# A change to a kernel

A Trainium2 kernel in raw Bass. Each change is traced through the code before it is run; then its result is given, and at the end why.

## The inputs

From the reference program:

~~~python
D_MODEL = 2048
BATCH = 1
SEQ = 256
DEPTH = 1
DEC_BATCH = 8
DEC_SEQ = 8
PAST_LEN = 2048
PAGE_SIZE = 128
MIX = D_MODEL
HEAD_DIM = 64
ATT_WIDTH = MIX // 2
N_HEADS = ATT_WIDTH // HEAD_DIM
SSM_WIDTH = MIX // 4
SSM_GROUP = 16
N_SSM_GROUPS = SSM_WIDTH // SSM_GROUP
SSM_STATE = 64
CONV_CH = MIX // 4
CONV_K = 3
ATT_PATTERNS = ((128, 1), (512, 4), (2048, 16))
ATT_SPAN = 128
ATT_BLOCK = 128
ATT_MAX_WINDOW = 2048
D_FF = -(-8 * D_MODEL // (3 * 256)) * 256
IN_COLS = 3 * ATT_WIDTH + SSM_WIDTH + 3 * CONV_CH
SPLITS = (ATT_WIDTH, 2 * ATT_WIDTH, 3 * ATT_WIDTH, 3 * ATT_WIDTH + SSM_WIDTH,
          3 * ATT_WIDTH + SSM_WIDTH + CONV_CH, 3 * ATT_WIDTH + SSM_WIDTH + 2 * CONV_CH)
DT_MIN = 0.001
DT_MAX = 0.1
RMS_EPS = 1e-6
NEG = -1e30
kernel_name = 'hymba_s5_shortconv_dilated_swa_step'
~~~

The reference program's inputs, by name, type and shape:

~~~text
x_prompt: float32 [1, 256, 2048]
x_sample: float32 [8, 8, 2048]
cache_kv: float32 [1, 8, 2048, 2, 16, 64]
state_conv: float32 [1, 8, 2, 512]
state_ssm_re: float32 [1, 8, 32, 64]
state_ssm_im: float32 [1, 8, 32, 64]
g_mix_norm: float32 [1, 2048]
w_in: float32 [1, 2048, 5120]
ssm_a_re: float32 [1, 32, 64]
ssm_a_im: float32 [1, 32, 64]
ssm_log_dt: float32 [1, 32]
ssm_b_re: float32 [1, 32, 64, 16]
ssm_b_im: float32 [1, 32, 64, 16]
ssm_c_re: float32 [1, 32, 16, 64]
ssm_c_im: float32 [1, 32, 16, 64]
ssm_d: float32 [1, 32, 16]
ssm_w_glu: float32 [1, 512, 512]
ssm_b_glu: float32 [1, 512]
conv_w: float32 [1, 3, 512]
g_out: float32 [1, 2048]
w_out: float32 [1, 2048, 2048]
g_ffn_norm: float32 [1, 2048]
w_gate: float32 [1, 2048, 5632]
w_up: float32 [1, 2048, 5632]
w_down: float32 [1, 5632, 2048]
g_final: float32 [2048]
~~~

## The kernel

This version passes the check below. Parts that the changes do not touch are left out, as marked.

~~~python
import math
from contextlib import ExitStack
import concourse.bass as bass
import numpy as np
from concourse import mybir
ALU = mybir.AluOpType
ACT = mybir.ActivationFunctionType
AX = mybir.AxisListType
F32 = mybir.dt.float32
F32R = mybir.dt.float32r
I32 = mybir.dt.int32
ds = bass.ds
P = 128
D_MODEL, SEQ, DEC_BATCH, DEC_SEQ, PAST_LEN = 2048, 256, 8, 8, 2048
NT = SEQ + DEC_BATCH * DEC_SEQ
KT = D_MODEL // P
N_HEADS, HEAD_DIM = 16, 64
ATT_WIDTH = N_HEADS * HEAD_DIM
SSM_WIDTH = CONV_CH = 512
SSM_GROUP, SSM_STATE = 16, 64
N_GROUPS = SSM_WIDTH // SSM_GROUP
ST = N_GROUPS * SSM_STATE // P
# ... lines 23 to 30 left out
ZH, ZGB, ZGC, ZU, ZQ, ZK, ZV = 0, 4, 8, 12, 16, 24, 32
NF = 8
# ... lines 33 to 37 left out
KEY_TILES = (KEYS_OLD + 512) // P
NKEYS = KEY_TILES * P + DEC_BATCH * DEC_SEQ
KU = 2 * P
KN = KEY_TILES * P // KU
# ... lines 42 to 46 left out
N_IN = IN_COLS // 512 * U_IN
# ... lines 48 to 52 left out
BT_SLOT, VN_SLOT = 18, 56
LATE_SLOTS = (58, 60)
LATE = len(LATE_SLOTS)
SCAN0, SCAN_SLOTS = 24, 42
PROMPT0 = 67
# ... lines 58 to 64 stand in the diff
    return np.where(count > 0, np.log(np.maximum(count, 1)) / SCALE, NEG).astype(np.float32)
def cache_positions():
# ... lines 67 to 86 left out
V_ARE, V_AIM, V_DT = 84, 100, 116
V_END = 132
class Steps:
# ... lines 90 to 93 left out
    def __call__(self, ins, wait=True):
        ins.then_inc(self.sem, 1)
        self.done += 1
        if wait:
# ... lines 98 to 104 left out
def build(nc, a, o):
    with ExitStack() as ctx:
# ... lines 107 to 109 left out
        class Region:
            def __init__(self, start, end):
                self.pos, self.end = start, end
            def take(self, name, shape, dt=F32):
                t = at(name, shape, dt, self.pos)
                self.pos += (4 * int(np.prod(shape[1:])) + 31) // 32 * 32
                assert self.pos <= self.end, (name, self.pos, self.end)
                return t
# ... lines 118 to 132 left out
        decay = keep.take("decay", [P, ST])
# ... lines 134 to 136 left out
        x1 = at("x1", [P, KT, NT], F32, X0)
        scan_place = Region(X0, X0 + 20480)
# ... lines 139 to 145 stand in the diff
        ysig = at("ysig", [P, NC, NT], F32, X0 + 4 * TILE)
        sqs = at("sqs", [P, NC, NT], F32, X0 + 4 * TILE)
# ... lines 148 to 150 left out
        vs = prompt_place.take("vs", [P, 2, P])
# ... lines 152 to 164 left out
        osb_late = at("osb_late", [P, LATE, 2 * P], F32, H0 + ZH * TILE)
# ... lines 166 to 168 left out
        base1 = powers_place.take("base1", [P, 2, ST, TB])
        base16 = powers_place.take("base16", [P, 2, ST, TB + 1])
# ... lines 171 to 178 left out
        qst = upper.take("qst", [P, 2, NF, 32])
        mask = upper.take("mask", [P, 3 * KU])
        mask_new = upper.take("mask_new", [P, (2 * DEC_BATCH - 1) * DEC_SEQ])
        vn = upper.take("vn", [P, ATT_WIDTH])
        osb = upper.take("osb", [P, 2 * P])
        static = upper.pos
        bt = upper.take("bt", [P, 2, NC, P])
        cmat = upper.take("cmat", [P, 2, ST, 32])
        ho = upper.take("ho", [P, 2, ST, STEP1])
# ... lines 188 to 192 left out
        btmp = early.take("btmp", [P, 4, ST, 32])
        params = Region(early.end, early.end + 4 * NKEYS)
        par = params.take("par", [P, 15 + 1, ST])
        pari = params.take("pari", [P, ST], I32)
        h0 = params.take("h0", [P, 2, ST, DEC_BATCH])
        ptmp_made = params.take("ptmp_made", [P, 2, SEQ])
        bmat = at("bmat", [P, 2, ST, 32], F32, params.end)
# ... lines 200 to 205 left out
        ps = ctx.enter_context(nc.psum_tensor("ps", [P, 8, 512], F32))
# ... lines 207 to 209 left out
        w_hi w_lo unit_done bank_done z_done x_done free0 free1 x_att
        den_ready den_turned sin_ready sin_done bt_ready bt_done bt_moved c_ready early_done keep_ready
# ... lines 212 to 218 stand in the diff
        names += [f"x_in{i}" for i in range(U_IN)] + [f"x_back{i}" for i in range(4)]
        names += [f"raw_in{i}" for i in range(RAW)] + [f"k_in{i}" for i in range(2)]
        names += [f"v_in{i}" for i in range(VS)]
        S = {n: ctx.enter_context(nc.semaphore(n)) for n in names}
# ... lines 223 to 226 left out
        rstd4 = rstd[:].rearrange("p (a n) -> p a n", a=1).to_broadcast([P, 4, NT])
# ... lines 228 to 244 left out
            return j == n - 1
        def scan_parts(s):
# ... lines 247 to 252 stand in the diff
            r, odd = divmod(s - PROMPT0, 2)
            return [r] if 0 <= r < NF and odd == step else []
        GLU0 = PROMPT0 + 5
        def fills(s):
            middle, end = [], []
# ... lines 258 to 282 stand in the diff
            for b in batches(s, 6):
                end.append((7, ("pt", b, 2)))
                end.append((4, ("av", b)))
            for b in batches(s, 5):
                end += [(6, ("pt", b, 0)), (7, ("pt", b, 1))]
# ... lines 288 to 293 stand in the diff
                if s == LATE_SLOTS[b] + 1:
                    end.append((7, ("turn", b)))
            return middle, end
        TURNS = sorted(range(DEC_BATCH), key=lambda b: LATE_SLOTS[b] + 1.5 if b < LATE else START_OF[b] + 11)
# ... lines 298 to 304 stand in the diff
                    "po": lambda: ("po_moved", key[1] + 1),
                    "glu": lambda: ("glu_sig", key[1] + 1),
                    "sum": lambda: ("var_ready", key[1] + 1),
                    "bt": lambda: ("bt_moved", key[1] + 1),
                    "vn": lambda: ("vn_moved", key[1] + 1),
                    "av": lambda: ("o_scaled", key[1] + 1),
                    "turn": lambda: ("o_moved", 4 * (TURNS.index(key[1]) + 1)),
                    "pt": lambda: ("pt_moved", 4 * key[1] + (key[2] + 1 if key[2] < 2 else 4)),
                    "score": lambda: ("s_masked", 6 * key[1] + (key[2] + 1 if key[2] < 4 else 6)),
                    "late": lambda: ("late_added", key[1] + 1)}[kind]()
        BEFORE, bank_last = {}, {}
        for s in range(SLOTS):
            for part in fills(s):
                for bank, key in part:
                    BEFORE[bank, key] = released(bank_last[bank]) if bank in bank_last else ("z_done", 8)
                    bank_last[bank] = key
        block = ctx.enter_context(nc.Block())
        @block.sync
        def _(sy):
# ... lines 324 to 339 left out
            def at_slot(s):
# ... lines 341 to 356 left out
                if s == 56:
# ... lines 358 to 364 stand in the diff
                    sy.wait_ge(S["state_done"], ST)
                    sy.dma_start(wglu[:], a["w_glu"]).then_inc(S["glu_in"], 16)
                    sy.dma_start(o["state"], ho[:]).then_inc(S["state_stored"], 16)
                if s == N_IN:
                    sy.wait_ge(S["m_ready"], NC)
# ... lines 370 to 376 stand in the diff
                        sy.dma_start(x1[:, 4 * c:4 * c + 4, :], a["xt"][:, 4 * c:4 * c + 4, :]).then_inc(S[f"x_back{c}"], 16)
# ... lines 378 to 389 left out
            key_slot = [START_OF[n // KN] + n % KN for n in range(DEC_BATCH * KN)]
            value_slot = [START_OF[n // KEY_TILES] + 6 + n % KEY_TILES // 2 for n in range(DEC_BATCH * KEY_TILES)]
            for s in range(SLOTS + 20):
# ... lines 393 to 396 left out
                for n in range(DEC_BATCH * KN):
# ... lines 398 to 423 left out
        def _(act):
# ... lines 425 to 431 left out
            def gained_high(first, c, n=4):
                for i in range(n * c, n * c + n):
                    act.activation(xh[:, i, :], x1[:, i, :], ACT.Copy, scale=vec[:, first + i:first + i + 1]).then_inc(S["m_hi"], 1)
# ... lines 435 to 437 left out
            def high(u):
                act.wait_ge(RAW_IN[u % RAW], 16 * (u // RAW + 1))
                act.wait_ge(S["unit_done"], u + 1)
                act.activation(whi[:, u % SPL, :], raw[:, u % RAW, :], ACT.Copy).then_inc(S["w_hi"], 1)
            def mixed_high(first, tile):
                for c in range(NC):
                    act.wait_ge(S["m_ready"], (0 if first == ZU else NC) + c + 1)
                    act.activation(xh[:, tile + c, :], z[:, first + c, :], ACT.Copy).then_inc(S["m_hi"], 1)
            def queries(b):
                if b >= 2:
                    act.wait_ge(S["k_used"], KN * (b - 1))
                if b == 0:
                    act.wait_ge(S["q_zero"], 1)
                    act.wait_ge(S["z_done"], 12)
                for e in range(2):
                    h = slice(64 * e, 64 * e + 64)
                    for i in range(2):
                        act.activation(qst[h, b % 2, i:NF:2, 16 * i + 8 * e:16 * i + 8 * e + 8],
                                       z[h, ZQ + i:ZQ + NF:2, SEQ + 8 * b:SEQ + 8 * b + 8], ACT.Copy).then_inc(S["q_ready"], 1)
# ... lines 457 to 459 left out
            def probabilities(b, g):
# ... lines 461 to 466 left out
                if g == 2:
                    act.activation(ptk_late[b][0:64, :] if b < LATE else ptk[0:64, KEY_TILES, :], ps[0:64, bank, 256:384], ACT.Copy).then_inc(S["pt_moved"], 1)
            def scale_output(b):
# ... lines 470 to 473 left out
                act.activation(osb_late[:, b, :] if b < LATE else osb[:], ps[:, 4, 0:2 * P], ACT.Copy, scale=rsum[:, 1, b:b + 1]).then_inc(S["o_scaled"], 1)
            def move_output(b):
                act.wait_ge(S["o_turned"], TURNS.index(b) + 1)
                bank = 7 if b < LATE else 4
                for e in range(2):
                    for i in range(2):
                        src = ps[64 * e:64 * e + 64, bank, P * i:P * i + P].rearrange("p (c n) -> p c n", n=32)
                        act.activation(z[64 * e:64 * e + 64, ZQ + i:ZQ + NF:2, SEQ + 8 * b:SEQ + 8 * b + 8],
                                       src[:, :, 16 * i + 8 * e:16 * i + 8 * e + 8], ACT.Copy).then_inc(S["o_moved"], 1)
# ... lines 483 to 489 left out
            def prompt_probabilities(r):
                for e in range(2):
                    act.wait_ge(S["ppt_done"], 2 * r + e + 1)
                    if r:
                        act.wait_ge(S["po_done"], r)
                    act.activation(ptp[:, e], ps[:, 6 + e, 0:3 * P], ACT.Copy).then_inc(S["ppt_moved"], 1)
            def att_high(i):
                if i == 0:
                    act.wait_ge(S["po_moved"], NF)
# ... lines 499 to 501 left out
                act.activation(ah[:, i, 0:SEQ], z[:, ZQ + i, 0:SEQ], ACT.Copy, scale=vec[:, gain:gain + 1]).then_inc(S["a_hi"], 1)
            act.wait_ge(S["vec_in"], 16)
            act.activation(rtmp[:, 0:1], vec[:, 0:1], ACT.Copy)
# ... lines 505 to 509 left out
            for s in range(SLOTS):
                if s + 3 < U_IN:
                    x_high(s + 3)
                if s == GLU0 - 1:
                    act.wait_ge(S["y_acc"], NC)
                    for c in range(NC):
                        act.activation(z[:, ZU + c, :], z[:, ZU + c, :], ACT.Gelu_apprx_tanh).then_inc(S["y_glu"], 1)
                if GLU0 <= s < GLU0 + NC:
                    c = s - GLU0
                    act.wait_ge(S["glu_done"], c + 1)
                    act.activation(ysig[:, c, :], ps[:, 5, 0:NT], ACT.Sigmoid, bias=vec[:, V_GLU + c:V_GLU + c + 1]) \
# ... lines 521 to 528 stand in the diff
                high(s + 2)
                if 1 <= s <= 4:
# ... lines 531 to 534 left out
                if s == 7:
                    act.wait_ge(S["sin_ready"], 2)
                    act.activation(par[:, 14:16, :], par[:, 12:14, :], ACT.Sin).then_inc(S["sin_done"], 1)
                if s == SUM_SSM - 1:
                    act.wait_ge(S["y_gated"], NC)
# ... lines 540 to 545 left out
                if ATT0 <= s < ATT0 + 2 * NC:
                    att_high(s - ATT0)
# ... lines 548 to 565 stand in the diff
                for b in batches(s, 6):
                    probabilities(b, 2)
# ... lines 568 to 579 stand in the diff
                    scale_output(b)
                for b in batches(s, -1):
                    queries(b)
                for b in batches(s, 4):
# ... lines 584 to 596 left out
            def split(which, it, j):
# ... lines 598 to 600 left out
                act.activation(whi[:, j % SPL, :], raw[:, j % RAW, :], ACT.Copy).then_inc(S["w_hi"], 1)
# ... lines 602 to 604 left out
            def h_high(it):
                act.wait_ge(S["h_ready"], it + 1)
                act.activation(hh[:, ds(it * 4, 4), :], hm[:, ds(it * 4, 4), :], ACT.Copy).then_inc(S["h_hi"], 1)
# ... lines 608 to 629 left out
            def final_gain(c):
                for i in range(4 * c, 4 * c + 4):
                    gain = V_FIN + i
                    act.activation(yout[:, i, :], x1[:, i, :], ACT.Copy, scale=vec[:, gain:gain + 1]).then_inc(S["y_gain"], 1)
# ... lines 634 to 652 left out
        def _(dve):
# ... lines 654 to 689 left out
            def evict(u, n):
# ... lines 691 to 696 left out
                if u < N_IN:
                    if BLOCKS[group] == 2:
                        dve.wait_ge(S["x_proj"], ST)
                    if BLOCKS[group] == 0:
                        dve.wait_ge(S["c_done"], ST)
# ... lines 702 to 707 left out
            def mask_scores(b, i):
                if i == 0:
                    if b:
                        dve.wait_ge(S["pt_done"], 3 * b)
                    else:
                        dve.wait_ge(S["mask_in"], 32)
                        dve.wait_ge(S["early_done"], 1)
                dve.wait_ge(S["k_used"], KN * b + i + 1)
                m = max(i - 2, 0) * KU
                v.tensor_tensor_reduce(out=sall[:, KU * i:KU * i + KU], in0=ps[:, 6, 0:KU], in1=mask[:, m:m + KU], scale=1.0, scalar=-3e38,
                                       op0=ALU.add, op1=ALU.max, accum_out=smax[:, i:i + 1]).then_inc(S["s_masked"], 1)
                if i < KN - 1:
                    return
                new = 8 * (DEC_BATCH - 1 - b)
                v.tensor_tensor_reduce(out=sall[:, KEY_TILES * P:NKEYS], in0=ps[:, 6, KU:KU + 64], in1=mask_new[:, new:new + 64], scale=1.0,
                                       scalar=-3e38, op0=ALU.add, op1=ALU.max, accum_out=smax[:, 5:6]).then_inc(S["s_masked"], 1)
                dve.wait_ge(S["s_masked"], 6 * b + 6)
                step(v.tensor_reduce(smax[:, 6:7], smax[:, 0:6], AX.X, ALU.max))
                v.tensor_scalar(smax[:, 7:8], smax[:, 6:7], -SCALE, None, ALU.mult).then_inc(S["s_max"], 1)
            def scan(i, part):
# ... lines 728 to 736 stand in the diff
                    step(v.tensor_tensor(tm[:, 1], tm[:, 1], tm[:, 2], ALU.subtract))
# ... lines 738 to 745 stand in the diff
                    step(v.tensor_tensor(tm[:, 2:4], tm[:, 2:4], s_, ALU.mult))
                if part == 4:
                    if i >= 2:
                        dve.wait_ge(S["c_done"], i // 2 * 2)
                    h = hb_odd if i % 2 else hb
                    step(v.tensor_tensor(h[:, 0], tm[:, 0], tm[:, 3], ALU.subtract), wait=False)
                    v.tensor_tensor(h[:, 1], tm[:, 2], tm[:, 1], ALU.add).then_inc(S["ssm_h"], 1)
                    dve.wait_ge(S["ssm_h"], i + 1)
                    v.tensor_copy(ho[:, :, i, :], h[:, :, SEQ - 1:NT:DEC_SEQ]).then_inc(S["state_done"], 1)
            def scan_output(it):
                dve.wait_ge(S["c_done"], 4 * it + 4)
                v.scalar_tensor_tensor(out=z[:, ZU + it, :], in0=z[:, ZU + it, :], scalar=vec[:, V_D + it:V_D + it + 1], in1=ps[:, 5, 0:NT],
                                       op0=ALU.mult, op1=ALU.add).then_inc(S["y_acc"], 1)
            def prompt_masks(r):
                if r == 0:
                    dve.wait_ge(S["pmask_in"], 16)
                    dve.wait_ge(S["state_done"], ST)
# ... lines 763 to 772 left out
            def prompt_norms(r):
                dve.wait_ge(S["pp_exp"], 4 * r + 4)
                step(v.reciprocal(pmax[:, 3, :], pmax[:, 2, :]))
                for e in range(2):
                    for t, (lo, hi) in enumerate(((0, P), (P, 3 * P))):
                        n = 2 * e + t
                        v.tensor_scalar(sp[:, e, lo:hi], sp[:, e, lo:hi], pmax[:, 3, n:n + 1], None, ALU.mult).then_inc(S["pp_norm"], 1)
# ... lines 780 to 787 left out
            def att_low(i):
                gain = V_OUT + 4 + i
# ... lines 790 to 795 stand in the diff
            gained_low(V_MIX, 0, 0, 2)
# ... lines 797 to 800 left out
            for s in range(SLOTS):
# ... lines 802 to 808 left out
                if s == SUM_SSM:
# ... lines 810 to 815 stand in the diff
                for r in prompt_pair(s, 0):
                    prompt_masks(r)
                parts = scan_parts(s)
                starts = [n for n, (_, part) in enumerate(parts) if part == 0]
                early_parts = starts[-1] + 1 if starts else 0
                for i, part in parts[:early_parts]:
                    scan(i, part)
                if is_last(s) and s >= 2 * U_IN - 1:
                    evict(s, 2)
# ... lines 825 to 840 stand in the diff
                    dve.wait_ge(S["c_in"], 16)
                    v.tensor_scalar(cmat[:, 1], cmat[:, 1], -1.0, None, ALU.mult).then_inc(S["c_ready"], 1)
                if s == BT_SLOT:
                    for i in range(2):
                        dve.wait_ge(S["bt_done"], i + 1)
                        v.tensor_copy(bt[:, i].rearrange("p c n -> p (c n)"), ps[:, 6 + i, :]).then_inc(S["bt_moved"], 1)
# ... lines 847 to 858 left out
                if s == ATT0 + 6:
                    dve.wait_ge(S["sq_ready"], 8)
                    att_sum(4, slice(0, SEQ))
                if s == ATT0 + 7:
# ... lines 863 to 881 stand in the diff
                for b in range(LATE):
# ... lines 883 to 886 left out
                if s == GLU0 + NC - 1:
                    for c in range(NC):
                        dve.wait_ge(S["glu_sig"], NC)
                        v.tensor_tensor(z[:, ZU + c, :], z[:, ZU + c, :], ysig[:, c, :], ALU.mult).then_inc(S["y_gated"], 1)
# ... lines 891 to 893 left out
                for i, part in parts[early_parts:]:
                    scan(i, part)
# ... lines 896 to 1002 left out
        def _(pool):
            g_ = nc.gpsimd
            step = Steps(pool, S["pool_step"])
            are, aim, ldt = (vec[:, c:c + ST] for c in (V_ARE, V_AIM, V_DT))
            def arr(i):
                return par[:, i, :]
# ... lines 1009 to 1015 left out
            def exp(out, x, k, r):
# ... lines 1017 to 1024 left out
                step(g_.tensor_scalar(k, k, 127.0, 1.0, ALU.add, ALU.max))
                step(g_.tensor_scalar(k, k, 8388608.0, None, ALU.mult))
# ... lines 1027 to 1032 stand in the diff
            exp(arr(MAG), arr(5), arr(3), arr(4))
            step(g_.tensor_tensor(arr(ANG), aim, arr(DT), ALU.mult))
            round_to(arr(3), arr(ANG), 1.0 / (2 * math.pi))
            turns = [6.28125, 0.0019350051879882812, 3.019916050e-07]
            both(arr(4), arr(3), -turns[0], arr(ANG), ALU.mult, ALU.add)
            for part in turns[1:]:
# ... lines 1039 to 1047 stand in the diff
            step(g_.tensor_tensor(arr(COS), arr(COS), arr(COS), ALU.mult))
            step(g_.tensor_scalar(arr(COS), arr(COS), -2.0, 1.0, ALU.mult, ALU.add))
# ... lines 1050 to 1057 left out
            step(g_.tensor_tensor(arr(8), arr(MAG), arr(SIN), ALU.mult))
            pool.wait_ge(S["den_turned"], 1)
# ... lines 1060 to 1070 stand in the diff
            step(g_.tensor_tensor(btmp[:, 0], bmat[:, 0], cf(9), ALU.mult))
            step(g_.tensor_tensor(btmp[:, 1], bmat[:, 1], cf(10), ALU.mult))
# ... lines 1073 to 1078 left out
            def powers(c_, s_):
                k = 1
                while k < TB:
                    ck_, sk_ = (x[:, :, k - 1:k].to_broadcast([P, ST, k]) for x in (c_, s_))
                    q = [ptmp_made[:, j // 2, P * (j % 2):P * (j % 2) + ST * k].rearrange("p (s n) -> p s n", n=k) for j in range(4)]
                    step(g_.tensor_tensor(q[0], c_[:, :, 0:k], ck_, ALU.mult), wait=False)
                    step(g_.tensor_tensor(q[1], s_[:, :, 0:k], sk_, ALU.mult), wait=False)
                    step(g_.tensor_tensor(q[2], c_[:, :, 0:k], sk_, ALU.mult), wait=False)
                    step(g_.tensor_tensor(q[3], s_[:, :, 0:k], ck_, ALU.mult))
                    step(g_.tensor_tensor(c_[:, :, k:2 * k], q[0], q[1], ALU.subtract), wait=False)
                    step(g_.tensor_tensor(s_[:, :, k:2 * k], q[2], q[3], ALU.add))
                    k *= 2
                q0, q1 = (ptmp_made[:, j, :].rearrange("p (s n) -> p s n", n=TB) for j in range(2))
                step(g_.tensor_tensor(q0, c_, c_, ALU.mult), wait=False)
                step(g_.tensor_tensor(q1, s_, s_, ALU.mult))
                step(g_.tensor_tensor(q0, q0, q1, ALU.add))
                step(g_.tensor_scalar(q0, q0, -0.5, 1.5, ALU.mult, ALU.add))
                step(g_.tensor_tensor(c_, c_, q0, ALU.mult), wait=False)
                step(g_.tensor_tensor(s_, s_, q0, ALU.mult))
            for j in range(2):
                step(g_.tensor_copy(base1[:, j, :, 0:1], par[:, 15 - j, :].rearrange("p (s n) -> p s n", n=1)))
            powers(base1[:, 0], base1[:, 1])
            step(g_.tensor_copy(base16[:, :, :, 1:2], base1[:, :, :, TB - 1:TB]), wait=False)
# ... lines 1102 to 1104 left out
            pool.wait_ge(S["h0_in"], 16)
            step(g_.tensor_copy(decay[:], arr(MAG)))
# ... lines 1107 to 1113 stand in the diff
            pool.wait_ge(S["sq_ready"], 4)
            step(g_.memset(keep_m[:], 1.0))
            step(g_.memset(keep_m[:, 0:1], 0.0), wait=False)
            g_.memset(keep_m[:, SEQ:NT:DEC_SEQ], 0.0).then_inc(S["early_done"], 1)
            pool.wait_ge(S["early_done"], 1)
            def table(i):
                c_, s_ = tab[:, i % 2, 0, :], tab[:, i % 2, 1, :]
                if i >= 2:
                    pool.wait_ge(S["ssm_h"], i - 1)
                near = [base1[:, j, i:i + 1, :].to_broadcast([P, TB, TB]) for j in range(2)]
                far = [base16[:, j, i:i + 1, 0:TB].rearrange("p c (a b) -> p (c a) b", b=1).to_broadcast([P, TB, TB]) for j in range(2)]
                cq, sq_, q0, q1 = (x.rearrange("p (a b) -> p a b", b=TB) for x in (c_[:, 0:SEQ], s_[:, 0:SEQ], ptmp[:, 0], ptmp[:, 1]))
                step(g_.tensor_tensor(cq, far[0], near[0], ALU.mult), wait=False)
                step(g_.tensor_tensor(sq_, far[1], near[0], ALU.mult), wait=False)
                step(g_.tensor_tensor(q0, far[1], near[1], ALU.mult), wait=False)
                step(g_.tensor_tensor(q1, far[0], near[1], ALU.mult), wait=False)
                for j, x in enumerate((c_, s_)):
                    slots = x[:, SEQ:NT].rearrange("p (b s) -> p b s", s=DEC_SEQ)
                    step(g_.tensor_copy(slots, base1[:, j, i:i + 1, 0:DEC_SEQ].to_broadcast([P, DEC_BATCH, DEC_SEQ])), wait=j == 1)
                step(g_.tensor_tensor(cq, cq, q0, ALU.subtract), wait=False)
# ... lines 1134 to 1141 stand in the diff
            pool.wait_ge(S["z_done"], 36)
            pool.wait_ge(S["halo_in"], 16)
            pool.wait_ge(S["glu_done"], NC)
# ... lines 1145 to 1147 left out
            step(g_.memset(cu[:, :, 0:2], 0.0), wait=False)
            step(g_.tensor_tensor(cu[:, :, 2:SEQ + 2], z[:, ZGC:ZGC + NC, 0:SEQ], z[:, ZH:ZH + NC, 0:SEQ], ALU.mult), wait=False)
            step(g_.tensor_copy(sam[:, :, :, 0:2], halo[:].rearrange("p c (b j) -> p c b j", j=2)), wait=False)
            for c in range(NC):
                last = g_.tensor_tensor(sam[:, c, :, 2:], zs(ZGC)[:, c], zs(ZH)[:, c], ALU.mult)
                if c < NC - 1:
                    step(last, wait=False)
# ... lines 1155 to 1177 left out
        def _(pe):
# ... lines 1179 to 1189 left out
            def project(i):
                if i == 0:
                    pe.wait_ge(S["bt_moved"], 2)
                    pe.wait_ge(S["u_turned"], 32)
                for plane, src in enumerate((z[:, ZU:ZU + NC, :], zr)):
                    fill(6 + plane, "x", i)
                    row = 32 * ((i + 2 * plane) % 4)
                    q = slice(row, row + 32)
                    last = t_.matmul(ps[:, 6 + plane, 0:NT], bt[q, plane, i // 4, :], src[q, i // 4, :], start=True, stop=True,
                                     tile_position=(row, 0))
                last.then_inc(S["x_proj"], 1)
            def read_out(i):
                pe.wait_ge(S["ssm_h"], i + 1)
# ... lines 1203 to 1211 left out
                last.then_inc(S["c_done"], 2)
            def scores(b, i):
                if i == 0:
                    pe.wait_ge(S["q_ready"], 4 * (b + 1))
                fill(6, "score", b, i)
                def heads(cols, keys):
                    for half in range(2):
                        for c in range(4):
                            last = t_.matmul(ps[32 * c:32 * c + 32, 6, cols], qst[:, b % 2, 2 * c + half, :], keys(2 * c + half),
                                             start=(half == 0), stop=(half == 1), tile_position=(0, 32 * c))
                    return last
                if i == KN - 1:
                    heads(slice(KU, KU + NT - SEQ), lambda f: z[:, ZK + f, SEQ:NT])
                n = KN * b + i
                pe.wait_ge(K_IN[n % 2], 16 * (n // 2 + 1))
                heads(slice(0, KU), lambda f: kt[:, n % 2, f, :]).then_inc(S["k_used"], 1)
            def turn_probabilities(b, g):
                if g == 0:
                    pe.wait_ge(S["p_exp"], b + 1)
                bank = 7 if g else 6
                fill(bank, "pt", b, g)
                for i in range(4 if g < 2 else 2):
                    n = 4 * g + i
                    last = t_.transpose(ps[:, bank, P * i:P * i + P], sall[:, P * n:P * n + P], ident[:])
                if g == 2:
                    last = t_.transpose(ps[0:64, bank, 256:384], sall[:, KEY_TILES * P:NKEYS], ident[:])
                last.then_inc(S["pt_done"], 1)
# ... lines 1239 to 1243 left out
            def values(b, j):
                if j == 0:
                    fill(4, "av", b)
                pe.wait_ge(S["pt_moved"], 4 * b + (j // 4 + 1 if j < 8 else 4))
                if j == KEY_TILES - 1 and b >= LATE:
                    pe.wait_ge(S["vn_moved"], 2)
                    weigh(4, ptk[0:64, KEY_TILES, :], vn[0:64, :], False, False)
                n = KEY_TILES * b + j
                pe.wait_ge(V_IN[n % VS], 16 * (n // VS + 1))
                weigh(4, ptk[:, j, :], vt[:, n % VS, :], j == 0, j == KEY_TILES - 1).then_inc(S["v_used"], 1)
            def turn_output(b):
                bank, src = (4, osb) if b >= LATE else (7, osb_late[:, b, :])
                if b >= LATE:
                    pe.wait_ge(S["o_scaled"], b + 1)
                fill(bank, "turn", b)
                for i in range(2):
                    last = t_.transpose(ps[:, bank, P * i:P * i + P], src[:, P * i:P * i + P], ident[:])
                last.then_inc(S["o_turned"], 1)
# ... lines 1262 to 1270 left out
            def prompt_values(r):
                fill(5, "vs", r)
                for i in range(2):
                    last = t_.transpose(ps[:, 5, P * i:P * i + P], z[:, ZV + r, P * i:P * i + P], ident[:])
                last.then_inc(S["vs_done"], 1)
            def turn_prompt(r):
                for e in range(2):
                    pe.wait_ge(S["pp_norm"], 4 * r + 2 * e + 2)
                    fill(6 + e, "ppt", r, e)
                    for i in range(3):
                        last = t_.transpose(ps[:, 6 + e, P * i:P * i + P], sp[:, e, P * i:P * i + P], ident[:])
                    last.then_inc(S["ppt_done"], 1)
            def prompt_output(r):
                pe.wait_ge(S["vs_moved"], r + 1)
                fill(5, "po", r)
                pe.wait_ge(S["ppt_moved"], 2 * r + 2)
                for k, cols, start, stop in ((0, slice(0, P), True, True), (0, slice(P, SEQ), True, False), (1, slice(P, SEQ), False, True)):
                    for e in range(2):
                        h = slice(64 * e, 64 * e + 64)
                        probs = ptp[:, e, cols.start + P * k:cols.stop + P * k]
                        last = t_.matmul(ps[h, 5, cols], vs[:, k, h], probs, start=start, stop=stop)
                last.then_inc(S["po_done"], 1)
            def glu(n):
                fill(5, "glu", n)
                pe.wait_ge(S["glu_in"], 16)
                pe.wait_ge(S["y_glu"], NC)
                for k in range(NC):
                    last = t_.matmul(ps[:, 5, 0:NT], wglu[:, k, P * n:P * n + P], z[:, ZU + k, :], start=(k == 0), stop=(k == NC - 1))
                last.then_inc(S["glu_done"], 1)
            def middle(s):
# ... lines 1301 to 1313 stand in the diff
                    pe.wait_ge(S["sq_added"], 1)
# ... lines 1315 to 1319 left out
                if s == SUM_CONV:
                    fill(5, "sum", 2)
# ... lines 1322 to 1331 stand in the diff
                    for i in range(2):
                        fill(6 + i, "bt", i)
# ... lines 1334 to 1336 left out
                if s == VN_SLOT:
                    pe.wait_ge(S["z_done"], 28)
                    for c in range(2):
                        fill(6 + c, "vn", c)
# ... lines 1341 to 1361 stand in the diff
                        pe.wait_ge(S["vn_moved"], 2)
                        pe.wait_ge(S["pt_moved"], 4 * b + 4)
                        weigh(7, ptk_late[b][0:64, :], vn[0:64, :], True, True).then_inc(S["late_done"], 1)
                    if s == LATE_SLOTS[b] + 1:
                        pe.wait_ge(S["late_added"], b + 1)
                        turn_output(b)
            def unit(u):
# ... lines 1369 to 1371 left out
                for n in range(4):
# ... lines 1373 to 1380 left out
                    for kk in range(2):
# ... lines 1382 to 1384 left out
                        else:
                            part = (u - N_IN) // 8
                            k = (12, 0)[part] + 2 * j + kk
                            ready = KT + NC * part + 2 * j + kk + 1
# ... lines 1389 to 1507 left out
    arr = np.asarray
# ... lines 1509 to 1560 left out
~~~

## The check

Each version is built for the chip and then run in the instruction-level simulator with its race detector on. The run must end, and the outputs must be finite and agree with the reference within bounds. A version can fail by a data race, a semaphore race, a deadlock, NaN or inf, wrong values, a read of memory that it has not written, or a refusal by the build. The simulator fills memory that was never written with NaN and refuses most reads of bytes that still belong to an earlier tile.

## Change 1, to the kernel above

~~~diff
--- before.py
+++ after.py
@@ -58,7 +58,7 @@
 SUM_SSM, SUM_CONV = 77, 84
 ATT0 = PROMPT0 + 18
 START_OF = (37, 43, 49, 55, 61, 67, 73, 79)
-SAMPLE_SLOT = START_OF[-1] + 13
+SAMPLE_SLOT = START_OF[-1] + 12
 def multiplicity(dist):
     return sum(((dist >= 0) & (dist <= w) & (dist % d == 0)).astype(np.int64) for w, d in PATTERNS)
 def log_mask(count):
@@ -139,7 +139,8 @@
         hb = scan_place.take("hb", [P, 2, NT])
         tab = scan_place.take("tab", [P, 2, 2, NT])
         tm = scan_place.take("tm", [P, 4, NT])
-        dec = scan_place.take("dec", [P, 2, NT])
+        dec = scan_place.take("dec", [P, NT])
+        xs = scan_place.take("xs", [P, 2, NT])
         keep_m = scan_place.take("keep_m", [P, NT])
         ptmp = scan_place.take("ptmp", [P, 2, SEQ])
         rstd_s = at("rstd_s", [P, NT], F32, X0)
@@ -212,7 +213,7 @@
         q_zero q_ready k_used s_masked s_max p_exp s_sum pt_done pt_moved v_used vn_done vn_moved
         o_scaled o_turned o_moved late_done late_added
         vs_done vs_moved ps_done ps_masked ps_max pp_exp pp_norm ppt_done ppt_moved po_done po_moved
-        tab_ready dec_ready x_proj x_rot x_scan ssm_h c_done y_acc state_done y_glu glu_done glu_sig y_gated
+        tab_ready dec_ready x_proj x_moved x_rot x_scan ssm_h c_done y_acc state_done y_glu glu_done glu_sig y_gated
         a_hi a_lo a_gain u_turned hb_pair
         conv_taps cu_ready conv_done m_ready pool_step dve_step
         h_gate h_ready h_hi h_lo last_bank x_last sq_tile y_gain y_first y_ready""".split()
@@ -247,6 +248,8 @@
             return [divmod(g, 5) for g in range(5 * ST) if SCAN0 + g * SCAN_SLOTS // (5 * ST) == s]
         def scan_slot(i, part):
             return SCAN0 + (5 * i + part) * SCAN_SLOTS // (5 * ST)
+        def projected(s):
+            return [i for i in range(ST) if scan_slot(i, 0) - 1 == s]
         def batches(s, step):
             return [b for b in range(DEC_BATCH) if START_OF[b] + step == s]
         def prompt_pair(s, step):
@@ -258,25 +261,16 @@
             for i in range(ST):
                 if scan_slot(i, 4) + 2 == s and i % 4 == 1:
                     middle.append((5, ("y", i // 4)))
-            for i, part in scan_parts(s):
-                if part == 0:
-                    middle += [(6, ("x", i)), (7, ("x", i))]
+            for i in projected(s):
+                middle += [(6, ("x", i)), (7, ("x", i))]
             for r in prompt_pair(s, 0):
                 middle += [(6, ("ps", r, 0)), (7, ("ps", r, 1))]
-                end.append((5, ("vs", r)))
-            for r in prompt_pair(s, 1):
-                middle += [(6, ("ppt", r, 0)), (7, ("ppt", r, 1))]
-                end.append((5, ("po", r)))
             if GLU0 <= s < GLU0 + NC:
                 middle.append((5, ("glu", s - GLU0)))
             if s == SUM_SSM:
                 middle.append((5, ("sum", 1)))
             if s == SUM_CONV:
                 middle.append((5, ("sum", 2)))
-            if s == BT_SLOT:
-                end += [(6, ("bt", 0)), (7, ("bt", 1))]
-            if s == VN_SLOT:
-                end += [(6, ("vn", 0)), (7, ("vn", 1))]
             for b in batches(s, 11):
                 if b >= LATE:
                     end.append((4, ("turn", b)))
@@ -288,6 +282,14 @@
             for step in range(5):
                 for b in batches(s, step):
                     end.append((6, ("score", b, step)))
+            for r in prompt_pair(s - 2, 0):
+                end.append((5, ("po", r)))
+            for r in prompt_pair(s, 1):
+                end += [(6, ("ppt", r, 0)), (7, ("ppt", r, 1)), (5, ("vs", r))]
+            if s == BT_SLOT:
+                end += [(6, ("bt", 0)), (7, ("bt", 1))]
+            if s == VN_SLOT:
+                end += [(6, ("vn", 0)), (7, ("vn", 1))]
             for b in range(LATE):
                 if s == LATE_SLOTS[b]:
                     end.append((7, ("late", b)))
@@ -298,7 +300,7 @@
         def released(key):
             kind = key[0]
             return {"y": lambda: ("y_acc", key[1] + 1),
-                    "x": lambda: ("x_rot", key[1] + 1),
+                    "x": lambda: ("x_moved", key[1] + 1),
                     "ps": lambda: ("ps_masked", 4 * key[1] + 2 * key[2] + 2),
                     "ppt": lambda: ("ppt_moved", 2 * key[1] + key[2] + 1),
                     "vs": lambda: ("vs_moved", key[1] + 1),
@@ -358,7 +360,7 @@
                     sy.wait_ge(S["z_done"], 28)
                     sy.dma_start(o["kv"][:, NF:2 * NF, :], z[:, ZV:ZT, :]).then_inc(S["v_stored"], 16)
                 if s == PROMPT0 - 3:
-                    sy.wait_ge(S["tab_ready"], ST)
+                    sy.wait_ge(S["dec_ready"], ST)
                     sy.dma_start(pmask[:], a["consts"][:, C_PROMPT:C_KEEP]).then_inc(S["pmask_in"], 16)
                 if s == PROMPT0 + 3:
                     sy.wait_ge(S["c_done"], ST)
@@ -370,7 +372,7 @@
                     sy.wait_ge(S["po_done"], 3)
                     for c in range(2):
                         sy.dma_start(x1[:, 4 * c:4 * c + 4, :], a["xt"][:, 4 * c:4 * c + 4, :]).then_inc(S[f"x_back{c}"], 16)
-                if s == PROMPT0 + 16:
+                if s == PROMPT0 + 17:
                     sy.wait_ge(S["po_done"], NF)
                     sy.wait_ge(S["po_moved"], NF)
                     for c in range(2, 4):
@@ -521,8 +523,11 @@
                         .then_inc(S["glu_sig"], 1)
                 for r in prompt_pair(s, 0):
                     prompt_exponents(r)
-                for r in prompt_pair(s, 1):
-                    prompt_probabilities(r)
+                for i in projected(s):
+                    act.wait_ge(S["x_proj"], i + 1)
+                    if i:
+                        act.wait_ge(S["x_rot"], i)
+                    act.activation(xs[:], ps[:, 6:8, 0:NT], ACT.Copy).then_inc(S["x_moved"], 1)
                 if s == N_IN - 1:
                     act.wait_ge(S["unit_done"], SPL + N_IN)
                     mixed_high(ZU, 12)
@@ -548,18 +553,6 @@
                 if s in (ATT0 + 3, ATT0 + 5):
                     c = (s - ATT0 - 3) // 2
                     act.activation(sqa[:, 4 * c:4 * c + 4, 0:SEQ], z[:, ZQ + 4 * c:ZQ + 4 * c + 4, 0:SEQ], ACT.Square).then_inc(S["sq_ready"], 1)
-                for r in prompt_pair(s, 0):
-                    act.wait_ge(S["vs_done"], r + 1)
-                    if r:
-                        act.wait_ge(S["po_done"], r)
-                    act.activation(vs[:].rearrange("p a n -> p (a n)"), ps[:, 5, 0:2 * P], ACT.Copy).then_inc(S["vs_moved"], 1)
-                for r in prompt_pair(s, 1):
-                    act.wait_ge(S["po_done"], r + 1)
-                    act.activation(z[:, ZQ + r, 0:SEQ], ps[:, 5, 0:SEQ], ACT.Copy).then_inc(S["po_moved"], 1)
-                if s == VN_SLOT:
-                    for c in range(2):
-                        act.wait_ge(S["vn_done"], c + 1)
-                        act.activation(vn[0:64, 512 * c:512 * c + 512], ps[0:64, 6 + c, :], ACT.Copy).then_inc(S["vn_moved"], 1)
                 for b in batches(s, 11):
                     if b >= LATE:
                         move_output(b)
@@ -568,12 +561,24 @@
                 for b in batches(s, 5):
                     probabilities(b, 0)
                     probabilities(b, 1)
+                for r in prompt_pair(s - 2, 0):
+                    act.wait_ge(S["po_done"], r + 1)
+                    act.activation(z[:, ZQ + r, 0:SEQ], ps[:, 5, 0:SEQ], ACT.Copy).then_inc(S["po_moved"], 1)
+                for r in prompt_pair(s, 1):
+                    prompt_probabilities(r)
+                    act.wait_ge(S["vs_done"], r + 1)
+                    act.activation(vs[:].rearrange("p a n -> p (a n)"), ps[:, 5, 0:2 * P], ACT.Copy).then_inc(S["vs_moved"], 1)
+                if s == VN_SLOT:
+                    for c in range(2):
+                        act.wait_ge(S["vn_done"], c + 1)
+                        act.activation(vn[0:64, 512 * c:512 * c + 512], ps[0:64, 6 + c, :], ACT.Copy).then_inc(S["vn_moved"], 1)
                 for b in range(LATE):
                     if s == LATE_SLOTS[b] + 1:
                         move_output(b)
                 if s == SAMPLE_SLOT:
                     act.wait_ge(S["o_moved"], 4 * DEC_BATCH)
                     act.activation(sqa[:, :, SEQ:NT], z[:, ZQ:ZQ + NF, SEQ:NT], ACT.Square).then_inc(S["sq_ready"], 1)
+                if s == SAMPLE_SLOT + 1:
                     act.wait_ge(S["a_gain"], 1)
                     act.activation(ah[:, :, SEQ:NT], zg[:], ACT.Copy).then_inc(S["a_hi"], 1)
                 for b in batches(s, 10):
@@ -728,9 +733,9 @@
                 c_, s_ = (tab[:, i % 2, j:j + 1, :].to_broadcast([P, 2, NT]) for j in range(2))
                 if part == 0:
                     dve.wait_ge(S["tab_ready"], i + 1)
-                    dve.wait_ge(S["x_proj"], i + 1)
-                    step(v.tensor_tensor(tm[:, 0:2], ps[:, 6:8, 0:NT], c_, ALU.mult), wait=False)
-                    v.tensor_tensor(tm[:, 2:4], ps[:, 6:8, 0:NT], s_, ALU.mult).then_inc(S["x_rot"], 1)
+                    dve.wait_ge(S["x_moved"], i + 1)
+                    step(v.tensor_tensor(tm[:, 0:2], xs[:], c_, ALU.mult), wait=False)
+                    v.tensor_tensor(tm[:, 2:4], xs[:], s_, ALU.mult).then_inc(S["x_rot"], 1)
                 if part == 1:
                     dve.wait_ge(S["x_rot"], i + 1)
                     step(v.tensor_tensor(tm[:, 0], tm[:, 0], tm[:, 3], ALU.add), wait=False)
@@ -738,8 +743,8 @@
                     step(v.tensor_tensor(tm[:, 0:2, SEQ:NT:DEC_SEQ], tm[:, 0:2, SEQ:NT:DEC_SEQ], ho[:, :, i, 1:STEP1], ALU.add))
                 if part == 2:
                     dve.wait_ge(S["dec_ready"], i + 1)
-                    v.tensor_tensor_scan(tm[:, 2:4].rearrange("p a n -> p (a n)"), dec[:].rearrange("p a n -> p (a n)"),
-                                         tm[:, 0:2].rearrange("p a n -> p (a n)"), 0.0, ALU.mult, ALU.add).then_inc(S["x_scan"], 1)
+                    step(v.tensor_tensor_scan(tm[:, 2], dec[:], tm[:, 0], 0.0, ALU.mult, ALU.add), wait=False)
+                    v.tensor_tensor_scan(tm[:, 3], dec[:], tm[:, 1], 0.0, ALU.mult, ALU.add).then_inc(S["x_scan"], 1)
                 if part == 3:
                     dve.wait_ge(S["x_scan"], i + 1)
                     step(v.tensor_tensor(tm[:, 0:2], tm[:, 2:4], c_, ALU.mult), wait=False)
@@ -790,6 +795,7 @@
                 dve.wait_ge(S["a_hi"], i + 1)
                 v.scalar_tensor_tensor(out=al[:, i, 0:SEQ], in0=z[:, ZQ + i, 0:SEQ], scalar=vec[:, gain:gain + 1],
                                        in1=ah[:, i, 0:SEQ].bitcast(F32), op0=ALU.mult, op1=ALU.subtract).then_inc(S["a_lo"], 1)
+            sample = slice(SEQ, NT)
             def att_sum(n, cols):
                 step(v.tensor_tensor(sqa[:, 0:n, cols], sqa[:, n:2 * n, cols], sqa[:, 0:n, cols], ALU.add))
             dve.wait_ge(S["vec_in"], 16)
@@ -810,6 +816,8 @@
                     variance(5, NC, 2)
                 if s == SUM_CONV:
                     variance(5, NC, 3)
+                for r in prompt_pair(s, 1):
+                    prompt_norms(r)
                 for it in range(NC):
                     if scan_slot(4 * it + 3, 4) + 2 == s:
                         scan_output(it)
@@ -825,16 +833,17 @@
                     evict(s, 3)
                 if s == N_IN - 1:
                     mixed_low(ZU, 12, KT)
+                for step_ in range(KN):
+                    for b in batches(s, step_):
+                        mask_scores(b, step_)
                 low(s + 2)
-                for r in prompt_pair(s, 0):
-                    prompt_norms(r)
                 if 3 <= s < 7:
                     add_squares(s - 2)
                 if s == 9:
                     scales(0)
-                if s == 10:
+                if s == 2:
                     dve.wait_ge(S["den_ready"], 1)
-                    v.reciprocal(par[:, 4, :], par[:, 3, :]).then_inc(S["den_turned"], 1)
+                    v.reciprocal(par[:, 10, :], par[:, 10, :]).then_inc(S["den_turned"], 1)
                 if 10 <= s < 14:
                     evict(U_IN - 1, s - 10)
                 if s == 12:
@@ -863,19 +872,16 @@
                     att_sum(2, slice(0, SEQ))
                     att_sum(1, slice(0, SEQ))
                 if s == SAMPLE_SLOT:
-                    sample = slice(SEQ, NT)
                     dve.wait_ge(S["o_moved"], 4 * DEC_BATCH)
                     gains = vec[:, V_OUT + 4:V_OUT + 4 + NF].rearrange("p (f n) -> p f n", n=1).to_broadcast([P, NF, NT - SEQ])
                     v.tensor_tensor(zg[:], z[:, ZQ:ZQ + NF, sample], gains, ALU.mult).then_inc(S["a_gain"], 1)
+                if s == SAMPLE_SLOT + 2:
                     dve.wait_ge(S["a_hi"], NF + 1)
                     v.tensor_tensor(al[:, :, sample], zg[:], ah[:, :, sample].bitcast(F32), ALU.subtract).then_inc(S["a_lo"], 1)
                     dve.wait_ge(S["sq_ready"], 9)
                     att_sum(4, sample)
                     att_sum(2, sample)
                     v.tensor_tensor(sqa[:, 0, sample], sqa[:, 1, sample], sqa[:, 0, sample], ALU.add).then_inc(S["sq_added"], 1)
-                for step_ in range(KN):
-                    for b in batches(s, step_):
-                        mask_scores(b, step_)
                 for b in batches(s, 5):
                     dve.wait_ge(S["p_exp"], b + 1)
                     v.reciprocal(rsum[:, 1, b:b + 1], rsum[:, 0, b:b + 1]).then_inc(S["s_sum"], 1)
@@ -1027,6 +1033,10 @@
                 step(g_.tensor_copy(pari[:], k))
                 step(g_.tensor_tensor(out, out, pari[:].bitcast(F32), ALU.mult))
             pool.wait_ge(S["vec_in"], 16)
+            step(g_.tensor_tensor(arr(9), are, are, ALU.mult), wait=False)
+            step(g_.tensor_tensor(arr(10), aim, aim, ALU.mult))
+            g_.tensor_tensor(arr(10), arr(9), arr(10), ALU.add).then_inc(S["den_ready"], 1)
+            g_.memset(qst[:], 0.0).then_inc(S["q_zero"], 1)
             DT, MAG, ANG = 0, 1, 2
             exp(arr(DT), ldt, arr(3), arr(4))
             step(g_.tensor_tensor(arr(5), are, arr(DT), ALU.mult))
@@ -1039,9 +1049,6 @@
                 both(arr(4), arr(3), -part, arr(4), ALU.mult, ALU.add)
             g_.tensor_scalar(arr(12), arr(4), 3.1415925, -3.1415925, ALU.min, ALU.max).then_inc(S["sin_ready"], 1)
             pool.wait_ge(S["sin_ready"], 1)
-            step(g_.tensor_tensor(arr(3), are, are, ALU.mult))
-            step(g_.tensor_tensor(arr(4), aim, aim, ALU.mult))
-            g_.tensor_tensor(arr(3), arr(3), arr(4), ALU.add).then_inc(S["den_ready"], 1)
             g_.tensor_scalar(arr(13), arr(12), 0.5, None, ALU.mult).then_inc(S["sin_ready"], 1)
             pool.wait_ge(S["sin_done"], 1)
             SIN, COS = 14, 15
@@ -1060,11 +1067,11 @@
             step(g_.tensor_tensor(arr(5), arr(7), are, ALU.mult))
             step(g_.tensor_tensor(arr(6), arr(8), aim, ALU.mult))
             step(g_.tensor_tensor(arr(5), arr(5), arr(6), ALU.add))
-            step(g_.tensor_tensor(arr(9), arr(5), arr(4), ALU.mult))
+            step(g_.tensor_tensor(arr(9), arr(5), arr(10), ALU.mult))
             step(g_.tensor_tensor(arr(5), arr(8), are, ALU.mult))
             step(g_.tensor_tensor(arr(6), arr(7), aim, ALU.mult))
             step(g_.tensor_tensor(arr(5), arr(5), arr(6), ALU.subtract))
-            step(g_.tensor_tensor(arr(10), arr(5), arr(4), ALU.mult))
+            step(g_.tensor_tensor(arr(10), arr(5), arr(10), ALU.mult))
             pool.wait_ge(S["b_in"], 16)
             def cf(i):
                 return par[:, i, :].rearrange("p (s a) -> p s a", a=1).to_broadcast([P, ST, 32])
@@ -1107,7 +1114,6 @@
             held = decay[:].rearrange("p (s a) -> p s a", a=1).to_broadcast([P, ST, DEC_BATCH])
             for j in range(2):
                 step(g_.tensor_tensor(ho[:, j, :, 1:STEP1], h0[:, j], held, ALU.mult), wait=j == 1)
-            g_.memset(qst[:], 0.0).then_inc(S["q_zero"], 1)
             pool.wait_ge(S["bt_done"], 2)
             pool.wait_ge(S["q_zero"], 1)
             pool.wait_ge(S["m_lo"], KT)
@@ -1134,8 +1140,7 @@
                 g_.tensor_tensor(sq_, sq_, q1, ALU.add).then_inc(S["tab_ready"], 1)
                 if i:
                     pool.wait_ge(S["x_scan"], i)
-                g_.tensor_tensor(dec[:], keep_m[:].rearrange("p (a n) -> p a n", a=1).to_broadcast([P, 2, NT]),
-                                 decay[:, i:i + 1].rearrange("p (a n) -> p a n", a=1).to_broadcast([P, 2, NT]), ALU.mult).then_inc(S["dec_ready"], 1)
+                g_.tensor_scalar(dec[:], keep_m[:], decay[:, i:i + 1], None, ALU.mult).then_inc(S["dec_ready"], 1)
                 pool.wait_ge(S["tab_ready"], i + 1)
             for i in range(ST):
                 table(i)
@@ -1301,13 +1306,10 @@
                 for i in range(1, ST, 2):
                     if scan_slot(i, 4) + 2 == s:
                         read_out(i)
-                for i, part in scan_parts(s):
-                    if part == 0:
-                        project(i)
+                for i in projected(s):
+                    project(i)
                 for r in prompt_pair(s, 0):
                     prompt_scores(r)
-                for r in prompt_pair(s, 1):
-                    turn_prompt(r)
                 if GLU0 <= s < GLU0 + NC:
                     glu(s - GLU0)
                 if s == 8:
@@ -1322,10 +1324,26 @@
                     pe.wait_ge(S["sq_ready"], 6)
                     sums(sqc, range(NC), 5)
             def end(s):
-                for r in prompt_pair(s, 0):
+                for b in batches(s, 11):
+                    if b >= LATE:
+                        turn_output(b)
+                for b in batches(s, 6):
+                    turn_probabilities(b, 2)
+                for b in batches(s, 5):
+                    turn_probabilities(b, 0)
+                    turn_probabilities(b, 1)
+                for step in range(KN):
+                    for b in batches(s, step):
+                        scores(b, step)
+                for step in range(6, 11):
+                    for b in batches(s, step):
+                        values(b, 2 * step - 12)
+                        values(b, 2 * step - 11)
+                for r in prompt_pair(s - 2, 0):
+                    prompt_output(r)
+                for r in prompt_pair(s, 1):
+                    turn_prompt(r)
                     prompt_values(r)
-                for r in prompt_pair(s, 1):
-                    prompt_output(r)
                 if s == BT_SLOT:
                     pe.wait_ge(S["bt_ready"], 3)
                     pe.wait_ge(S["ident_in"], 16)
@@ -1341,21 +1359,6 @@
                         for i in range(4):
                             last = t_.transpose(ps[0:64, 6 + c, P * i:P * i + P], z[:, ZV + 4 * c + i, SEQ:NT], ident[:])
                         last.then_inc(S["vn_done"], 1)
-                for b in batches(s, 11):
-                    if b >= LATE:
-                        turn_output(b)
-                for b in batches(s, 6):
-                    turn_probabilities(b, 2)
-                for b in batches(s, 5):
-                    turn_probabilities(b, 0)
-                    turn_probabilities(b, 1)
-                for step in range(KN):
-                    for b in batches(s, step):
-                        scores(b, step)
-                for step in range(6, 11):
-                    for b in batches(s, step):
-                        values(b, 2 * step - 12)
-                        values(b, 2 * step - 11)
                 for b in range(LATE):
                     if s == LATE_SLOTS[b]:
                         fill(7, "late", b)
~~~

### Trace

1. The hunks, in order.
- `SAMPLE_SLOT` goes from 92 to 91.
- `dec` shrinks to [P, NT], `xs` [P, 2, NT] is new, and `keep_m` and `ptmp` slide up.
- The semaphore `x_moved` is added.
- `projected(s)` moves projection one slot ahead of scan part 0.
- `fills` and the PE's `end` are reordered together: prompt transposes, `vs`, `po`, `bt` and `vn` now follow the scores; `po` runs at `prompt_pair(s - 2, 0)`.
- Banks 6/7 after "x" are released by `x_moved`.
- The `pmask` DMA waits `dec_ready`; the x_back 2/3 DMA moves to PROMPT0+17.
- ACT copies the projection into `xs`; its prompt and `vn` copies move later, and the sample `ah` write goes to SAMPLE_SLOT+1.
- DVE reads `xs`, scans in two halves, runs norms and `mask_scores` earlier, and takes the denominator's reciprocal at slot 2.
- Pool computes the denominator in `arr(9)`/`arr(10)` first, zeroes `qst` first, and makes `dec` by `tensor_scalar`.

2. Space in `scan_place`, limit 20480 bytes: hb 2560, tab 5120, tm 5120, dec 1280, xs 2560, keep_m 1280, ptmp 2048, total 19968. It fits. `xs` is bytes 14080 to 16640, `keep_m` 16640 to 17920, `ptmp` 17920 to 19968. `ysig` and `sqs` at 5120 to 10240 do not meet `xs`.

3. Can the `pmask` DMA land on live bytes? Its place is left out. Before the change it waited only `tab_ready` 16, while `dec` (12800 to 15360) and `keep_m` (15360 to 16640) were still read afterwards. In a passing kernel `pmask` therefore avoided 12800 to 16640, which contains all of `xs`. If it lies above 16640, it now meets `keep_m` and `ptmp`; both were last read by Pool at or before the `dec` write that raises `dec_ready` to 16. The new wait covers that. `dec_ready` 16 needs `x_scan` 15, part 2 of i=14, slot 24+72*42//80=61, three slots before the DMA at 64.

4. Who writes `xs` before the first read? Part-0 slots are 24+21i//8: 24, 26, 29, 31, ... 60, 63. Projection is at 23, 25, 28, ... 62. At slot 23 PE does `project(0)`, ACT waits `x_proj` 1 and copies, `x_moved` becomes 1, and DVE at 24 waits `x_moved` 1. For i=1, ACT at 25 waits `x_rot` 1, raised by DVE at slot 24. For i=15, ACT at 62 waits `x_rot` 15 from slot 60. Both directions are ordered. ACT may read PSUM and write SBUF. Banks 6 and 7 are refilled only after `x_moved` i+1, so no collision follows.

5. Does the ACT wait before `high(s + 2)` close a cycle? PE reaches `middle(s)` with weights split in earlier slots; its fill waits on releases of slot s-1 or earlier. `project(0)` also waits `u_turned` 32, one slot earlier than before; the lines that raise it are left out. `bt_moved` is raised at slot 18. Nothing printed forms a cycle.

6. Does `fills` match PE order per bank? End order in both is turn, pt 2, pt 0/1, scores, po, ppt, vs, bt, vn, late, late turn (`av` uses bank 4 alone with turns). Slot 56: score(3,1) then vn on bank 6; vn waits `s_masked` 20, raised by DVE's `mask_scores` at 56. Slot 59: x14 on bank 7 waits `late_added` 1 from slot 58; turn 0 then waits `x_moved` 15, which ACT gives earlier in slot 59.

7. Prompt pairs. r=0: ps at 67, norms, ppt and vs at 68, po at 69. At 68 ppt waits `s_masked` 32 for score(5,1); DVE runs norms, then `mask_scores`, and in PE's `end` the scores come before ppt. ACT's `prompt_probabilities` follows `high(s + 2)` and cannot starve the weights. The removed `po_done` r wait before the `vs` copy: `prompt_probabilities(r)`, directly ahead on ACT, holds the same wait. Middle, r=2: glu0 at 72 waits `po_moved` 2 (ACT, 71); vs2 waits `glu_sig` 1; glu1 at 73 waits `vs_moved` 3; po2 waits `glu_sig` 2, all earlier in ACT's order. Last: vs7 at 82, po7 at 83, sum 2 at 84 waits `po_moved` 8. The sync wait for `po_done` 8 moves from 83 to 84, in step with po7.

8. The split scan: the first half is `step(..., wait=False)` and only the second raises `x_scan`. Is the first half done when `x_scan` is seen? The Trainium skill's PSUM page states that VectorE's queue is strict FIFO, and the skill warns that a dependent read needs a semaphore. Part 3 does wait `x_scan` after the later instruction, the increment that covers both. Pool waits `x_scan` i before rewriting `dec`. `keep_m` is 0 at column 0 and at 256, 264, ..., so two scans from 0.0 equal the flattened one.

9. Pool's denominator. `arr(9)` is issued without waiting; the `arr(10)` step waits for the total of two, so both are landed. The sum into `arr(10)` raises `den_ready`; DVE inverts it in place at slot 2; Pool waits `den_turned` 1 before `arr(9)` is rewritten and `arr(10)` multiplied. The printed lines between use 0 to 8 and 12 to 15; some helper lines are left out. DVE's early wait depends on Pool's first ops and `vec_in` only.

10. `qst` zeroed first: it is taken before `static = upper.pos`, and its first printed writer, `queries`, waits `q_zero` 1. Whether an early tile shares those bytes stands in left-out lines; nothing printed places one there. The `tensor_scalar` with `decay[:, i:i + 1]` is SBUF only, with fp32 operands of matching partitions.

11. Sample tail. The last turn, b=7, is at slot 79+11=90, so ACT has raised `o_moved` to 32 by 90. Slot 91: ACT squares (`sq_ready` 9), DVE makes `zg`. Slot 92: `att_high(7)` raises `a_hi` to 8, then the sample makes it 9 after `a_gain`. Slot 93: DVE waits `a_hi` 9 and `sq_ready` 9. The `unit` code indexes two parts of eight units after N_IN=80, so slots run to 95 and slot 93 exists. DVE's wait for `sq_ready` 8 at slot 91 is met by ACT in slot 90.

12. Weighing. No fault follows from the printed lines. The riskiest new access is ACT's write of `xs` against DVE's read and against `pmask`; `act.wait_ge(S["x_rot"], i)` and `dve.wait_ge(S["x_moved"], i + 1)` close the first, and the address argument of step 3 closes the second. What remains is `u_turned` at slot 23 and the bytes under `qst`, both decided by unseen lines. The forecast is a pass.

Verdict before the run: it passes the check (chance of passing: 77 in 100).

### Result

The version passed the check. It also gave the right result on a Trainium2 chip.

## Why change 1 passed

A near version failed with a data race:

~~~text
RaceCondition: Single-core race (core 0)
WRITE(pmask_74) without proper synchronization with prior op READ(keep_m_66) which is Pool instruction #316, but this WRITE is only synchronized with Pool instructions through #315. The current op is SDMA packets on HWDGE queue of SP (qSPDynamicHW) engines 0,1,2,3,4,5,6,7,8,9,10,11,12,13,14,15 (#153 on engine 0).
[cut]
~~~

From that version to this one:

~~~diff
--- before.py
+++ after.py
@@ -361,5 +361,5 @@
                     sy.dma_start(o["kv"][:, NF:2 * NF, :], z[:, ZV:ZT, :]).then_inc(S["v_stored"], 16)
                 if s == PROMPT0 - 3:
-                    sy.wait_ge(S["tab_ready"], ST)
+                    sy.wait_ge(S["dec_ready"], ST)
                     sy.dma_start(pmask[:], a["consts"][:, C_PROMPT:C_KEEP]).then_inc(S["pmask_in"], 16)
                 if s == PROMPT0 + 3:
~~~

The place most likely to break is the reuse of `scan_place` bytes by the `pmask` DMA. With `dec` halved and `xs` added, `keep_m` moves from bytes 15360–16640 to 16640–17920 of that region, where `ptmp` used to begin. In `table(i)` Pool first issues the operation that raises `tab_ready`, then waits for `x_scan`, and only then reads `keep_m` in `g_.tensor_scalar(dec[:], keep_m[:], decay[:, i:i + 1], None, ALU.mult).then_inc(S["dec_ready"], 1)`.

So `tab_ready` at 16 leaves the last `keep_m` read outstanding. The near version waited on just that. Its message names WRITE(pmask_74) against READ(keep_m_66), Pool #316, with synchronization only through #315; likely these are the last `dec` operation and the `tab_ready` operation before it. It also shows that the two tiles overlap, which the printed allocation does not.

Here `sy.wait_ge(S["dec_ready"], ST)` waits for the reading instruction's own increment. In the kernel before the change the same `tab_ready` wait passed because `keep_m` lay lower; Pool's `ptmp` reads finish no later than the `tab_ready` increment. The deciding rule, that a wait must cover the last reader of reused bytes, comes from the code and the message. The version also gave the right result on the chip.

The trace in hindsight. The forecast was right. Step 3 decided it: it placed `keep_m` in the bytes `pmask` might meet and closed the pair with `dec_ready` 16, whose increment belongs to the last reader. One detail of step 1 is false: `prompt_norms` does not run earlier, since it moves from `prompt_pair(s, 0)` to `prompt_pair(s, 1)`, one slot later though nearer the start of that slot, as step 7 has it. The printed lines contradict no other step. The near version's message settles the doubt left by the unseen place of `pmask`: it does meet `keep_m`. The pass settles the `u_turned` wait at slot 23 and the bytes under `qst`, both of which rested on left-out lines, as did the slot range to 95 in step 11. Step 3's claim that `pmask` avoids `xs` was an inference from the earlier kernel's pass, and this pass agrees with it.

To carry over. When a tile in a reused region is resized and its neighbours slide, find the last reader of each moved tile on each engine and check that the wait before the later overwrite covers it, directly or through a chain of waits: for a compute instruction, for example, by that reader's increment or that of a later compute instruction of the same engine, not by that of an earlier one.
